# A change to a kernel

A Trainium2 kernel in Tile. Each change is traced through the code before it is run; then its result is given, and at the end why.

## The inputs

From the reference program:

~~~python
D_MODEL = 1024
BATCH = 1
SEQ = 512
DEPTH = 1
MEM_LEN = 256
EPS = 1e-6
ATT_HEAD_DIM = 64
ATT_WIDTH = D_MODEL // 2
ATT_HEADS = ATT_WIDTH // ATT_HEAD_DIM
DILATED_CONFIGS = ((128, 1), (512, 4), (2048, 16))
ATT_BLOCK = 128
ROPE_THETA = 500000.0
ROPE_DIM = ATT_HEAD_DIM // 4
M_WIDTH = D_MODEL - ATT_WIDTH
M_HEADS = 4
M_HEAD_DIM = M_WIDTH // M_HEADS
CONV_WIDTH = 4
M_CHUNK = 128
IN_WIDTH = 3 * ATT_WIDTH + 3 * M_WIDTH + 2 * M_HEADS
MIX_WIDTH = ATT_WIDTH + M_WIDTH
X_HEADS = 4
X_HEAD_DIM = 64
X_WIDTH = X_HEADS * X_HEAD_DIM
N_GROUPS = 4
EXPERTS_PER_GROUP = 4
N_EXPERTS = N_GROUPS * EXPERTS_PER_GROUP
TOP_K = 2
EXPERT_FF = 512
MOE_BLOCK = 128
DEPTH_2 = 2
GRID_W = 64
NA_HEADS = 8
NA_HEAD_DIM = 64
NA_WIDTH = NA_HEADS * NA_HEAD_DIM
NA_ROWS = 8
NA_COLS = 16
Q_BLOCK_COLS = 16
KEY_BAND_COLS = Q_BLOCK_COLS + NA_COLS
N_COL_BLOCKS = GRID_W // Q_BLOCK_COLS
F_GROUPS = 4
F_GROUP_DIM = 128
F_WIDTH = F_GROUPS * F_GROUP_DIM
D_FF = 2816
RMS_EPS = 1e-6
def setup_inputs(seed=0):
    out = dict(first_inputs(seed))
    for name, value in second_inputs(seed + 1).items():
        if name != "x":
            out[name + "_2"] = value
    return out
def setup_inputs(seed=0):
    import zlib
    import numpy as np
    out = dict(_drawn_inputs(seed))
    spreads = {}
    factors = {'b_i': 64.0,
     'g_mhn': 3.216,
     'skip_m': 2.984,
     'g_cross': 6.892,
     'g_mem': 6.278,
     'b_router_g': 33.408,
     'b_router_e': 26.032,
     'mix_gate_bias_2': 2.873,
     'g_ffn': 8.0}
    for name, (base, spread) in spreads.items():
        noise = np.random.default_rng([zlib.crc32(name.encode()), seed]).standard_normal(out[name].shape)
        drawn = base * np.exp(spread * noise) if base else spread * noise
        out[name] = __import__('jax').numpy.asarray(drawn.astype(out[name].dtype))
    for name, factor in factors.items():
        out[name] = (out[name] * factor).astype(out[name].dtype)
    return out
~~~

## The kernel

This version passes the check below. Parts that the changes do not touch are left out, as marked.

~~~python
import math
from contextlib import ExitStack
import numpy as np
import concourse.bacc as bacc
import concourse.bass as bass
import concourse.tile as tile
from concourse import mybir
from concourse._compat import with_exitstack
from concourse.bass_utils import run_bass_kernel_spmd
F32 = mybir.dt.float32
F32R = mybir.dt.float32r
I32 = mybir.dt.int32
# ... lines 13 to 15 left out
PSUM = bass.MemoryType.PSUM
DRAM = bass.MemoryType.DRAM
P = 128
T = 512
NB = T // P
D = 1024
KD = D // P
EPS = 1e-6
HALF = 512
MEM = 256
NH = 4
NE = 16
FF = 512
CAP = 96
OVF = 9
NRAW = 12
D_FF = 2816
KF = D_FF // P
# ... lines 34 to 36 left out
GV = dict(
    g_mix=0, g_cross=1, g_ffn=2, g_final=3, g_mem=4, ffn1_0=5, ffn1_1=6, mix_0=7, mix_1=8,
    ffn2_0=9, ffn2_1=10, final_2=11,
)
@with_exitstack
def tile_two_blocks(ctx, tc, a, out):
    nc = tc.nc
    pe, act, dve, pool, sp = nc.tensor, nc.scalar, nc.vector, nc.gpsimd, nc.sync
    base = ctx.enter_context(tc.tile_pool(name="base", bufs=1))
    first = ctx.enter_context(ExitStack())
    wp = first.enter_context(tc.tile_pool(name="wp", bufs=1, side="right"))
# ... lines 48 to 50 left out
    gvec = base.tile([P, len(GV) * KD], F32, name="gvec")
    mhalf = base.tile([P, 1], F32, name="mhalf")
    zeroc = base.tile([P, 1], F32, name="zeroc")
    onec = base.tile([P, 1], F32, name="onec")
# ... lines 55 to 60 left out
    def f32(ap):
        return ap.bitcast(F32)
    def split(hi, lo, src):
        act.copy(hi, src)
        dve.tensor_tensor(lo, src, f32(hi), op=ALU.subtract)
    def rsqrt(out_, ssq, scale):
        dve.tensor_scalar(out_, ssq, scale, EPS, op0=ALU.mult, op1=ALU.add)
        n = out_.shape[1]
        pool.tensor_tensor(out_, out_, mhalf.to_broadcast([P, n]), op=ALU.pow)
    lo_eng = [dve]
    def load_w(src, n, pl=None, eng=None):
        raw = (pl or wp).tile([P, n], F32, name="wraw", tag="wraw", bufs=NRAW if pl else 2)
        sp.dma_start(raw, src)
        hi = wp.tile([P, n], F32R, name="whi", tag="whi", bufs=3)
        act.copy(hi, raw)
        lo = wp.tile([P, n], F32R, name="wlo", tag="wlo", bufs=3)
        (eng or lo_eng[0]).tensor_tensor(lo, raw, f32(hi), op=ALU.subtract)
        return hi, lo
    def mm3(ps, lh, ll, rh, rl, first, last, more=False):
        pe.matmul(ps, lh, rh, start=first, stop=False, skip_group_check=more)
        pe.matmul(ps, lh, rl, start=False, stop=False, skip_group_check=more)
        pe.matmul(ps, ll, rh, start=False, stop=last, skip_group_check=more)
    def dense(ps, src, xs, kt, m=P, start=True, stop=True):
        for c0 in range(0, kt, 8):
            kc = min(8, kt - c0)
            hi, lo = load_w(src[:, c0 * m : (c0 + kc) * m], kc * m)
# ... lines 87 to 90 left out
    def drain(g):
        for _ in g:
            pass
    def merge(*gs):
        live = [[0.0, c, g] for g, c in gs]
# ... lines 96 to 110 left out
    def g_dense(pp, jobs, xs, tag="mm", bufs=None, n=T):
        ws = weights([(src, D) for src, _ in jobs])
        for _, evac in jobs:
            hi, lo = next(ws)
            ps = pp.tile([P, n], F32, name="mm", tag=tag, bufs=bufs)
# ... lines 116 to 122 left out
    def g_tok(pp, src, xs, nb, r, evac, bufs=None):
        ws = [load_w(src[c], 1024) for c in range(2)]
        for i in range(nb):
            ps = pp.tile([P, 256], F32, name="mm", tag="mm", bufs=bufs)
            for k in range(KD):
                hi, lo = ws[k // 4]
                w = slice(k % 4 * 256, k % 4 * 256 + 256)
                lh, ll = xs(k, i)
                mm3(ps, lh, ll, hi[:, w], lo[:, w], k == 0, k == KD - 1)
                if k % 4 == 3:
                    yield 12 * 256 / 2400
            c = r[:, i : i + 1]
            for j in range(2):
                hi, lo, src_ = evac(i, j, ps[:, j * P : (j + 1) * P])
                act.activation(hi, src_, AF.Copy, scale=c)
                dve.scalar_tensor_tensor(lo, src_, c, f32(hi), op0=ALU.mult, op1=ALU.subtract)
    class Values:
        def __init__(self, sb, nb, hi=None):
            if hi is None:
                hi = sb.tile([P, nb, 2, 3, 64], F32R, name="vh", tag="vh")
            self.t = [hi, sb.tile([P, nb, 2, 3, 64], F32R, name="vl", tag="vl")]
            for t in self.t:
                pool.memset(f32(t[:, :, :, 1, :]), 0.0)
        def evac(self, i, j, ps):
            hi, lo = (t[:, i, j, 0:3:2, :] for t in self.t)
# ... lines 148 to 162 stand in the diff
                sq_eng.tensor_tensor(dst, src, src, op=ALU.mult)
            if self.n:
                add_eng.tensor_tensor(self.acc, self.acc, dst, op=ALU.add)
            self.n += 1
        def g_stats(self, ps_pool, wide=True, tag="at", bufs=None):
            nb = self.nt // P
            col = ps_pool.tile([P, 8], F32, name="ncol", tag=tag, bufs=bufs)
            for i in range(nb):
                pe.matmul(
                    col[:, i : i + 1], self.acc[:, i * P : (i + 1) * P], onec, start=True, stop=True
                )
            self.r = self.pl.tile([P, nb], F32, name="rcol", tag="rcol", bufs=3)
            rsqrt(self.r, col[:, :nb], 1.0 / D)
            yield 0.7
            if wide:
                self.B = spread(ps_pool, self.r, self.nt, self.pl, tag, bufs)
                yield 0.9
# ... lines 180 to 195 stand in the diff
        c = GV[name] * KD + j
        return gvec[:, c : c + 1]
    class Operand:
        def __init__(self, n=T, pl=None, tag="xo", bufs=2):
            pl = pl or wp
            self.h = pl.tile([P, KD, n], F32R, name="xh", tag=tag, bufs=bufs)
            self.l = pl.tile([P, KD, n], F32R, name="xl", tag=tag, bufs=bufs)
        def put(self, j, src, g):
            act.activation(self.h[:, j, :], src, AF.Copy, scale=g)
            dve.scalar_tensor_tensor(
                self.l[:, j, :], src, g, f32(self.h[:, j, :]), op0=ALU.mult, op1=ALU.subtract
            )
        def cols(self, k):
            return self.h[:, k, :], self.l[:, k, :]
        def blk(self, k, i):
            s = slice(i * P, (i + 1) * P)
            return self.h[:, k, s], self.l[:, k, s]
    def residual(j, ps, scale, xo, norm, g):
        if scale == 1.0:
# ... lines 215 to 222 left out
    def g_attend(sb, ps, qk, vals, j, spans, mask, evac):
        nkb = max(k0 + n for k0, n in spans)
        order = range(nkb) if spans[0][1] == nkb or spans[-1][1] == nkb else (0, 3, 1, 2)
# ... lines 226 to 251 left out
        def turn(hh, i):
# ... lines 253 to 262 left out
            ph, pl = pts[hh]
            split(ph[:, k0 : k0 + nk, qs], pl[:, k0 : k0 + nk, qs], pt)
            return 0.125 * nk
        def values(hh):
            if hh == 0:
                box.append(ps.tile([P, T], F32, name="o", tag="at"))
            o, (ph, pl) = box[0], pts.pop(hh)
            cost = 0.0
            for b in order:
                qi = [i for i, (k0, nk) in enumerate(spans) if k0 <= b < k0 + nk]
                qs = slice(qi[0] * P, (qi[-1] + 1) * P)
                vh, vl = vals.head(j, hh, b)
                first, last = hh == 0 and b == 0, hh == 1 and b == order[-1]
                mm3(o[:, qs], vh, vl, ph[:, b, qs], pl[:, b, qs], first, last)
# ... lines 277 to 280 left out
        units = [(hh, i) for hh in range(2) for i in range(len(spans))]
        lag = 2
        steps = []
        for n in range(len(units) + lag + 1):
            if n < len(units):
                steps.append((scores, units[n]))
            m = n - lag - 1
            if m >= 0 and units[m][1] == len(spans) - 1:
                steps.append((values, units[m][:1]))
            if lag <= n < len(units) + lag:
                steps.append((turn, units[n - lag]))
        for f, args in steps:
            yield f(*args)
# ... lines 294 to 305 stand in the diff
        for j in range(0, KD, 2):
            mem = sb.tile([P, 2, MEM], F32, name="mem", tag="ya", bufs=4)
            sp.dma_start(mem, a["memT"][:, j : j + 2, :])
            for k in range(2):
                mop.put(j + k, mem[:, k, :], gcol("g_mem", j + k))
                mnorm.add(mem[:, k, :], dve)
        kx = []
        mr = {}
        def kx_evac(pst):
            z = sb.tile([P, MEM], F32, name="z", tag="t1")
            dve.tensor_tensor(z, pst, mr["B"], op=ALU.mult)
            h = kvp.tile([P, MEM], F32R, name="kxh", tag="kxh", bufs=2)
            l = kvp.tile([P, MEM], F32R, name="kxl", tag="kxl", bufs=2)
            split(h, l, z)
            kx.append((h, l))
        def x_in():
            for j in range(KD):
                xt = sb.tile([P, T], F32, name="xt", tag=("ym" if j < 4 else "qk"), bufs=4 if j < 4 else 8)
                sp.dma_start(xt, a["xT"][:, j, :])
                yield 1.3
                xo.put(j, xt, gcol("g_mix", j))
# ... lines 327 to 334 left out
        drain(merge((k_mem(), 5.2), (x_in(), 10.4)))
        vx = Values(kvp, 2)
        drain(g_tok(ps, a["w_xv"], mop.blk, 2, mr["c"], vx.evac, bufs=2))
        rcol, rB = norm.stats(ps)
# ... lines 339 to 366 left out
        dve.tensor_tensor(tsin, tsin, rB, op=ALU.mult)
        dve.tensor_tensor(tcos, tcos, rB, op=ALU.mult)
# ... lines 369 to 377 left out
        def rope(dst, scale):
            def evac(pst):
# ... lines 380 to 385 left out
                hl = [sb.tile([P, T], F32R, name="qk", tag="qk", bufs=8) for _ in range(2)]
# ... lines 387 to 389 left out
        ya = [sb.tile([P, T], F32, name="ya", tag="ya", bufs=4) for _ in range(4)]
# ... lines 391 to 411 left out
            pg = ps.tile([36, T], F32, name="mm", tag="mm", bufs=2)
# ... lines 413 to 492 left out
                pq = ps.tile([P, T], F32, name="mm", tag="mm", bufs=2)
# ... lines 494 to 576 left out
        drain(a_dense(0, qk[0]))
        for j in range(4):
            if j == 0:
                drain(gates())
                drain(gate_cols())
            drain(merge((a_att(j, qk[j]), 9.3), (m_dense(j), 20.7 if j % 2 == 0 else 10.4)))
            if j < 3:
                drain(merge((m_heads(j), 11), (a_dense(j + 1, qk[j + 1]), 10.4 if j % 2 == 0 else 20.7)))
            else:
                drain(merge((m_heads(j), 11), (w_out_a(), 15.6)))
# ... lines 587 to 594 left out
        norm = Norm()
        xo = Operand()
# ... lines 597 to 603 left out
            xt = sb.tile([P, T], F32, name="xt", tag="xt", bufs=2)
# ... lines 605 to 622 left out
    erp = est.enter_context(tc.tile_pool(name="erp", bufs=1))
    with ExitStack() as st:
        sb = st.enter_context(tc.tile_pool(name="xsb", bufs=1))
        ps = st.enter_context(tc.tile_pool(name="xps", bufs=6, space=PSUM))
        rcol, rB = norm.stats(ps)
# ... lines 628 to 639 left out
        jobs = [(a["w_xq"][j], q_evac(qx[j])) for j in range(2)]
# ... lines 641 to 644 left out
        drain(g_dense(ps, jobs[:1], xo.cols, bufs=2))
        drain(merge((x_att(0), 9.7), (g_dense(ps, jobs[1:], xo.cols, bufs=2), 5.2)))
        drain(x_att(1))
        norm = Norm()
        xo = Operand()
        for j in range(KD):
            pst = ps.tile([P, T], F32, name="mm", tag="mm", bufs=2)
# ... lines 652 to 657 left out
    with ExitStack() as st:
        sb = st.enter_context(tc.tile_pool(name="esb", bufs=1))
        ps = st.enter_context(tc.tile_pool(name="eps", bufs=4, space=PSUM))
        rcol, _ = norm.stats(ps)
# ... lines 662 to 704 left out
        dve.tensor_tensor(gex, glog, bc(gmax.unsqueeze(2), NB, 4), op=ALU.subtract)
# ... lines 706 to 751 left out
        ends = sm("ends", NE)
        dve.tensor_tensor_scan(ends, nbk, zz, 0.0, op0=ALU.add, op1=ALU.add)
        dve.tensor_tensor(tab, ends, nbk, op=ALU.subtract)
# ... lines 755 to 759 left out
        dve.tensor_tensor(rowm, rowm, bc(tab.unsqueeze(1), NB, NE), op=ALU.mult)
        dve.tensor_tensor(rowm, rowm, bc(ecap.unsqueeze(1), NB, NE), op=ALU.add)
# ... lines 762 to 770 left out
        for c, ao, at in ((0, a1, at1), (1, a2, at2)):
# ... lines 772 to 774 left out
        for c, at in ((0, at1), (1, at2)):
# ... lines 776 to 814 left out
            xe = sb.tile([CAP, D], F32, name="xe", tag="xe", bufs=2)
# ... lines 816 to 849 left out
            py = [ps.tile([CAP, 512], F32, name="py", tag="at") for _ in range(2)]
# ... lines 851 to 865 left out
        for e in range(NE + 1):
            w13 = [(a[w][e, f], 1024, erp) for w in ("w1", "w3") for f in range(4)] if e < NE else []
            w2 = [(a["w2"][e - 1, k], D, erp) for k in range(4)] if e else []
            srcs += w13[:6] + w2 + w13[6:]
        ws = weights(srcs, 2)
        xes = [gather(idx[:, e : e + 1]) for e in range(2)]
        pgu, g = None, None
        for e in range(NE + 1):
            if e < NE:
                xh = turn_x(xes[e])
# ... lines 876 to 891 left out
        with tc.For_i(0, nov, 1) as ob:
# ... lines 893 to 906 left out
            xh = turn_x(gather(oix[:, 0:1]))
            one = bass.ds(eid, 1)
            ws = weights(
                [
                    (a[w][one, f].rearrange("e p n -> (e p) n"), 1024, erp)
                    for w in ("w1", "w3", "w2")
                    for f in range(4)
                ]
            )
            pn = gu()
            for p_ in pn:
# ... lines 918 to 923 stand in the diff
                y2 = wp.tile([P, 2, 2, D], F32, name="y2", tag="xo", bufs=2)
            ys.append(y2[:, i % 2])
            sp.dma_start(
                ys[i], y_dram[2 * P * i : 2 * P * (i + 1)].rearrange("(p c) d -> p c d", c=2)
            )
        for i in range(NB):
            yy = ys[i]
            y = yy[:, 0, :]
            act.activation(y, y, AF.Copy, scale=wt1[:, i : i + 1])
            dve.scalar_tensor_tensor(
                y, yy[:, 1, :], wt2[:, i : i + 1], y, op0=ALU.mult, op1=ALU.add
            )
            for c in range(2):
                pt = ps.tile([P, 4, P], F32, name="pt", tag="at")
                for k in range(4):
                    kk_ = 4 * c + k
# ... lines 940 to 950 stand in the diff
        l = w2.tile([P, 512], F32R, name="wlo", tag="wlo", bufs=8)[:, :n]
        act.copy(h, src)
# ... lines 953 to 959 stand in the diff
        raw = load_raw(src)
        n_ = src.shape[-1]
        hl = [half(raw[:, c : min(c + 512, n_)]) for c in range(0, n_, 512)]
        def cols(c, n):
            h, l = hl[c // 512]
            return h[:, c % 512 : c % 512 + n], l[:, c % 512 : c % 512 + n]
        return cols
    def weights2(srcs, lag=1):
        ahead = []
        for i in range(len(srcs) + lag):
            if i < len(srcs):
                ahead.append(load_w2(srcs[i]))
            if i >= lag:
                yield ahead.pop(0)
    def g_dense2(pp, jobs, xs, kt=KD, bufs=None, after=None):
        ws = weights2([src for src, _ in jobs])
        for n, (_, evac) in enumerate(jobs):
            w = next(ws)
            ps = pp.tile([P, T], F32, name="mm", tag="mm", bufs=bufs)
# ... lines 979 to 985 left out
    def g_tok2(pp, src, xs, nb, norm, evac, bufs=None, after=None):
        ws = [load_w2(src[c]) for c in range(2)]
        for i in range(nb):
            ps = pp.tile([P, 256], F32, name="mm", tag="mm", bufs=bufs)
# ... lines 990 to 993 left out
            if after is not None:
                next(after, None)
            c = norm.r[:, i : i + 1]
            for j in range(2):
                hi, lo, src_ = evac(i, j, ps[:, j * P : (j + 1) * P])
                act.activation(hi, src_, AF.Copy, scale=c)
                dve.scalar_tensor_tensor(lo, src_, c, f32(hi), op0=ALU.mult, op1=ALU.subtract)
    class Operand2(Operand):
        def __init__(self):
            self.h = op.tile([P, 7, 4, 256], F32R, name="xh", tag="op")
            self.l = op.tile([P, 7, 4, 256], F32R, name="xl", tag="op")
            h, l = (t.rearrange("p a b c -> p (a b c)") for t in (self.h, self.l))
            n = KD * T
            self.h, self.l = (t[:, :n].rearrange("p (k n) -> p k n", k=KD) for t in (h, l))
            self.rest = [h[:, n + i * T : n + (i + 1) * T] for i in range(6)]
            self.rest += [l[:, n + i * T : n + (i + 1) * T] for i in range(2)]
            self.vals = l[:, n + 2 * T : n + 2 * T + NB * 384].rearrange(
                "p (b j s d) -> p b j s d", b=NB, j=2, s=3
            )
    class Winograd:
        B11, T1, T2, T3, T4, B21, B22 = range(7)
# ... lines 1015 to 1154 stand in the diff
        dve.scalar_tensor_tensor(x[:, j, :], ps, scale, x[:, j, :], op0=ALU.mult, op1=ALU.add)
        if norm is not None:
            norm.add(x[:, j, :])
    PAIRED = (0, 4, 1, 5, 2, 6, 3, 7)
    def ffn(w_i, w_o, norm, xo, gnext):
# ... lines 1160 to 1233 stand in the diff
            ps = st.enter_context(tc.tile_pool(name="nps", bufs=6, space=PSUM))
            wz = a["mix_w_in"][l]
            stats = norm.g_stats(ps)
            def hl_pair(name):
                return [sb.tile([P, T], F32R, name=name, tag="ring", bufs=16) for _ in range(2)]
            yn = [xo.rest[2 * j : 2 * j + 2] for j in range(4)]
            yf = []
            with ExitStack() as st2:
                at = st2.enter_context(tc.tile_pool(name="atb", bufs=1))
                cw = at.tile([P, 256], F32, name="cw")
                sp.dma_start(cw, a["dft_c"])
                cwh = at.tile([P, 256], F32R, name="cwh")
                cwl = at.tile([P, 256], F32R, name="cwl")
                split(cwh, cwl, cw)
                spans = [(0, 2), (0, 3), (1, 3), (2, 2)]
                soff = [0, 256, 256, 640]
                qk = [[] for _ in range(4)]
                vals = {}
                def q_evac(dst, sc):
                    def evac(pst):
                        z = sb.tile([P, T], F32, name="z", tag="ring", bufs=16)
                        dve.scalar_tensor_tensor(z, pst, sc, norm.B, op0=ALU.mult, op1=ALU.mult)
                        hl = hl_pair("qk")
# ... lines 1257 to 1298 left out
                drain(g_v(0, stats))
                drain(stats)
                drain(g_qk(0))
                drain(merge((g_att(0), 9.3), (g_qk(1), 10.4)))
                drain(merge((g_att(1), 9.3), (g_qk(2), 10.4)))
                drain(g_v(1))
                drain(merge((g_att(2), 9.3), (g_qk(3), 10.4)))
                drain(merge((g_att(3), 9.3), (g_u(), 20.7)))
# ... lines 1307 to 1338 left out
            for d in range(KD):
                gen = g_dense2(
                    ps, [(wz[12 + 8 * s + d], gate_evac(s, d)) for s in range(2)], xo.cols, bufs=2
                )
                drain(gen)
                ga, gf = gates[-2:]
                for src, ys, g in ((a["na_w_out"][l], yn, ga), (a["f_w_out"][l], yf, gf)):
                    def evac(pst, g=g):
                        dve.scalar_tensor_tensor(g, g, 1.0, pst, op0=ALU.add, op1=ALU.mult)
                    drain(g_dense2(ps, [(src[d], evac)], lambda k: ys[k], 4, bufs=2))
                pool.tensor_tensor(ga, ga, gf, op=ALU.add)
                gs.append(ga)
            go = []
            for d in range(KD):
                go.append(hl_pair("go"))
                split(*go[d], gs[d])
            nrm = Norm()
            xn = Winograd()
            ws = weights2([a["mix_w_o"][l, j] for j in PAIRED])
            for j in PAIRED:
                w = next(ws)
                pst = ps.tile([P, T], F32, name="mm", tag="mm", bufs=2)
# ... lines 1361 to 1368 stand in the diff
        if a.get("stop") == 4 + 3 * l:
            sp.dma_start(out, x)
            return
        norm, xo = mixer(l, norm, xo, f"ffn2_{l}")
        if a.get("stop") == 5 + 3 * l:
            sp.dma_start(out, x)
            return
        norm, xo = ffn(
            a["ffn2_w_in"][l], a["ffn2_w_out"][l], norm, xo, f"ffn1_{l + 1}" if l + 1 < L2 else None
        )
    with tc.tile_pool(name="lps", bufs=2, space=PSUM) as ps:
        rcol, rB = norm.stats(ps)
        for j in range(KD):
            dve.scalar_tensor_tensor(
                x[:, j, :], x[:, j, :], gcol("final_2", j), rB, op0=ALU.mult, op1=ALU.mult
            )
            sp.dma_start(out[:, j, :], x[:, j, :])
def _stat(w):
    *lead, k, f = w.shape
    n = len(lead)
# ... lines 1389 to 1405 left out
def _strip_index():
# ... lines 1407 to 1409 left out
    for j, keys in ((0, (0, 1)), (1, (0, 1, 2)), (3, (2, 3))):
        for m in keys:
            q = 16 * j + qc[:, None]
            k = 16 * m + kc[None, :]
            ws = np.clip(q - 8, 0, 48)
# ... lines 1415 to 1543 left out
~~~

## The check

Each version is built for the chip and then run in the instruction-level simulator with its race detector on. The run must end, and the outputs must be finite and agree with the reference within bounds. A version can fail by a data race, a semaphore race, a deadlock, NaN or inf, wrong values, a read of memory that it has not written, or a refusal by the build. The simulator fills memory that was never written with NaN and refuses most reads of bytes that still belong to an earlier tile. Tile gives a tile its slot at its first write; tiles of one tag take their slots in the order in which the code first writes them, while other ready work may be reordered; a deadlock over slots is found when the kernel is built. The race detector takes semaphore waits and drains, with what follows from them, as order. Queue order serves between TensorE's matmuls and transposes, except in the row-tile case below; on another engine it does not order a compute instruction's write after an earlier compute instruction's read, whatever the distance. It also counts as data races, when nothing orders them, two engines on one PSUM bank and 32-partition quadrant, reads included; two matmuls from different row tiles of one tiling mode into one bank and quadrant; and two Pool instructions in which different Q7 cores both read or both write the same 16 partitions, the cores being counted from each operand's start partition. A wait on an engine's compute instruction covers its earlier compute instructions. Most reads of SBUF or PSUM bytes last written under another tensor's name are refused, padding included.

## Change 1, to the kernel above

~~~diff
--- before.py
+++ after.py
@@ -148,15 +148,17 @@
             return hi, lo, ps.rearrange("p (s d) -> p s d", s=2)
         def head(self, j, hh, b):
             return [t[:, b, j, hh : hh + 2, :].rearrange("p s d -> p (s d)") for t in self.t]
+    norms = [wp]
     class Norm:
-        def __init__(self, nt=T, pl=base):
-            self.nt, self.pl = nt, pl
-            self.acc = pl.tile([P, nt], F32, name="acc", tag="acc", bufs=2)
+        def __init__(self, nt=T, pl=None, acc=None):
+            pl = pl or norms[0]
+            self.nt, self.pl, self.bufs = nt, pl, 2 if pl is wp else 1
+            self.acc = acc or pl.tile([P, nt], F32, name="acc", tag="acc")
             self.n = 0
         def add(self, src, sq_eng=None, add_eng=pool, g=1.0):
             dst = self.acc
             if self.n:
-                dst = self.pl.tile([P, self.nt], F32, name="sq", tag="sq", bufs=2)
+                dst = self.pl.tile([P, self.nt], F32, name="sq", tag="sq", bufs=self.bufs)
             if sq_eng is None:
                 act.activation(dst, src, AF.Square, scale=g)
             else:
@@ -180,16 +182,16 @@
         def stats(self, ps_pool, wide=True):
             drain(self.g_stats(ps_pool, wide))
             return (self.r, self.B) if wide else self.r
-    def spread(ps_pool, r, nt, pl, tag="at", bufs=None):
+    def spread(ps_pool, r, nt, pl, tag="at", bufs=None, out_=None):
         nb = nt // P
-        diag = pl.tile([P, nt], F32, name="diag", tag="sq", bufs=2)
+        diag = pl.tile([P, nt], F32, name="diag", tag="sq", bufs=2 if pl is wp else 1)
         for i in range(nb):
             dve.tensor_scalar(
                 diag[:, i * P : (i + 1) * P], ident, r[:, i : i + 1], None, op0=ALU.mult
             )
         bc = ps_pool.tile([P, nt], F32, name="rb", tag=tag, bufs=bufs)
         pe.matmul(bc, ones, diag, start=True, stop=True)
-        rB = pl.tile([P, nt], F32, name="rB", tag="rB", bufs=2)
+        rB = out_ or pl.tile([P, nt], F32, name="rB", tag="rB")
         act.copy(rB, bc)
         return rB
     def gcol(name, j):
@@ -294,12 +296,13 @@
     h_dram = dram.tile([T, D], F32, name="h_dram")
     y_dram = dram.tile([2 * T + 1, D], F32, name="y_dram")
     x_dram = dram.tile([P, KD, T], F32, name="x_dram")
+    colsum = base.tile([P, NB, 2], F32, name="colsum")
     kvx = ctx.enter_context(ExitStack())
     kvp = kvx.enter_context(tc.tile_pool(name="kvp", bufs=1, side="right"))
     with ExitStack() as st:
         sb = st.enter_context(tc.tile_pool(name="mixsb", bufs=1))
         ps = st.enter_context(tc.tile_pool(name="mixps", bufs=6, space=PSUM))
-        mnorm = Norm(MEM)
+        mnorm = Norm(MEM, sb)
         mop = Operand(MEM, sb, "pT", 2)
         norm = Norm()
         xo = Operand()
@@ -918,6 +921,11 @@
                 up(ws, p_, xh, range(4))
             down(ws, turn_g(glu(pn)), oox[:, 0:1])
             dve.tensor_scalar(obase, obase, float(CAP), None, op0=ALU.add)
+        cols = ps.tile([P, NB, 2], F32, name="cols", tag="mm")
+        one_g2 = sb.tile([P, KD, 2], F32, name="one_g2")
+        gf = gvec[:, GV["g_final"] * KD : GV["g_final"] * KD + KD]
+        dve.memset(one_g2, 1.0)
+        dve.tensor_tensor(one_g2[:, :, 1], gf, gf, op=ALU.mult)
         ys = []
         for i in range(NB):
             if i % 2 == 0:
@@ -940,11 +948,17 @@
                     pe.transpose(pt[:, k, :], y[:, kk_ * P : (kk_ + 1) * P], ident)
                 xs = x[:, 4 * c : 4 * c + 4, i * P : (i + 1) * P]
                 dve.tensor_tensor(xs, pt, xs, op=ALU.add)
+            sq = sb.tile([P, KD, P], F32, name="sqx", tag="xe", bufs=2)
+            act.activation(sq, x[:, :, i * P : (i + 1) * P], AF.Square)
+            for j in range(KD):
+                pe.matmul(cols[:, i, :], sq[:, j, :], one_g2[:, j, :], start=j == 0, stop=j == KD - 1)
+        dve.tensor_copy(colsum, cols)
     est.close()
     first.close()
     op = ctx.enter_context(tc.tile_pool(name="op", bufs=2))
     w2 = ctx.enter_context(tc.tile_pool(name="w2", bufs=1))
     fp = ctx.enter_context(tc.tile_pool(name="fp", bufs=1))
+    norms[0] = fp
     def half(src, eng=None):
         n = src.shape[-1]
         h = w2.tile([P, 512], F32R, name="whi", tag="whi", bufs=8)[:, :n]
@@ -953,7 +967,7 @@
         (eng or dve).tensor_tensor(l, src, f32(h), op=ALU.subtract)
         return h, l
     def load_raw(src):
-        raw = w2.tile([P, 1024], F32, name="wraw", tag="wraw", bufs=3)[:, : src.shape[-1]]
+        raw = w2.tile([P, 1024], F32, name="wraw", tag="wraw", bufs=4)[:, : src.shape[-1]]
         sp.dma_start(raw, src)
         return raw
     def load_w2(src):
@@ -1015,140 +1029,183 @@
         def __init__(self):
             self.h = op.tile([P, 7, 4, 256], F32R, name="th", tag="op")
             self.l = op.tile([P, 7, 4, 256], F32R, name="tl", tag="op")
-        def put(self, q, g):
-            xl, xh, gl, gh = x[:, q, :], x[:, q + 4, :], g(q), g(q + 4)
-            f = fp.tile([P, 7, 256], F32, name="f", tag="f")
-            dve.tensor_scalar(f[:, 0], xl[:, :256], gl, None, op0=ALU.mult)
-            dve.tensor_scalar(f[:, 5:7].rearrange("p a n -> p (a n)"), xh, gh, None, op0=ALU.mult)
-            dve.scalar_tensor_tensor(
-                f[:, 1], xl[:, 256:], gl, f[:, 0], op0=ALU.mult, op1=ALU.subtract
-            )
-            dve.scalar_tensor_tensor(
-                f[:, 3], xl[:, 256:], gl, f[:, 6], op0=ALU.mult, op1=ALU.subtract
-            )
-            dve.tensor_tensor(f[:, 2], f[:, 6], f[:, 1], op=ALU.subtract)
-            dve.tensor_tensor(f[:, 4], f[:, 5], f[:, 2], op=ALU.subtract)
-            act.copy(self.h[:, :, q, :], f)
-            dve.tensor_tensor(self.l[:, :, q, :], f, f32(self.h[:, :, q, :]), op=ALU.subtract)
+            self.f = {}
+        def part(self, c, q, src, g):
+            h, l = self.h[:, c, q, :], self.l[:, c, q, :]
+            act.activation(h, src, AF.Copy, scale=g)
+            dve.scalar_tensor_tensor(l, src, g, f32(h), op0=ALU.mult, op1=ALU.subtract)
+        def put(self, j, g):
+            q = j % 4
+            x1, x2 = x[:, j, :256], x[:, j, 256:]
+            if j < 4:
+                f = self.f[q] = fp.tile([P, 5, 256], F32, name="f", tag="f")
+                self.part(self.B11, q, x1, g)
+                dve.tensor_scalar(f[:, 0], x2, g, None, op0=ALU.mult)
+                dve.scalar_tensor_tensor(f[:, 1], x1, g, f[:, 0], op0=ALU.mult, op1=ALU.subtract)
+                self.part(self.T1, q, f[:, 1], -1.0)
+                return
+            f = self.f.pop(q)
+            dve.scalar_tensor_tensor(f[:, 2], x2, g, f[:, 1], op0=ALU.mult, op1=ALU.add)
+            dve.scalar_tensor_tensor(f[:, 4], x1, g, f[:, 2], op0=ALU.mult, op1=ALU.subtract)
+            self.part(self.B21, q, x1, g)
+            dve.scalar_tensor_tensor(f[:, 3], x2, g, f[:, 0], op0=ALU.mult, op1=ALU.subtract)
+            split(self.h[:, 2:5, q, :], self.l[:, 2:5, q, :], f[:, 2:5])
+            self.part(self.B22, q, x2, g)
         def col(self, c, q):
             return self.h[:, c, q, :], self.l[:, c, q, :]
-    def g_winograd(ps, sb, units, xt):
-        def prep(u):
-            r1, r2 = (load_raw(src) for src in units[u][:2])
-            a11, a12, a21, a22 = r1[:, :512], r1[:, 512:], r2[:, :512], r2[:, 512:]
-            s = sb.tile([P, 4, 512], F32, name="s", tag="S")
-            pool.tensor_tensor(s[:, 0], a21, a22, op=ALU.add)
-            pool.tensor_tensor(s[:, 1], s[:, 0], a11, op=ALU.subtract)
-            pool.tensor_tensor(s[:, 2], a12, s[:, 1], op=ALU.subtract)
-            pool.tensor_tensor(s[:, 3], a21, a11, op=ALU.subtract)
-            w = {}
-            yield w
-            for name, src in (
-                ("a11", a11), ("a12", a12), ("s1", s[:, 0]), ("s2", s[:, 1]), ("s4", s[:, 2]),
-                ("a22", a22), ("s3", s[:, 3]),
-            ):
-                w[name] = half(src)
-                yield w
-        def product(acc, a, c, first):
-            for q in range(4):
-                w = slice(q * P, (q + 1) * P)
-                bh, bl = xt.col(c, q)
-                mm3(
-                    acc, a[0][:, w], a[1][:, w], bh, bl, first and q == 0, q == 3, not first
+    class Unit:
+        def __init__(self, src, col, ev, n=4, near=False):
+            self.src, self.col, self.ev, self.n, self.near = src, col, ev, n, near
+        def load(self):
+            form = "p (q h n) -> p h q n" if self.near else "p (h q n) -> p h q n"
+            self.a = []
+            for src in self.src:
+                v = load_raw(src).rearrange(form, h=2, n=P)
+                self.a += [v[:, 0], v[:, 1]]
+            a11, a12, a21, a22 = self.a
+            self.t = [a11, None, None, a12, None, None, a22]
+            self.w = [None] * 7
+        def add(self, sb, k):
+            a11, a12, a21, a22 = self.a
+            to, p, q, o = (
+                (1, a21, a22, ALU.add), (2, self.t[1], a11, ALU.subtract),
+                (4, a12, self.t[2], ALU.subtract), (5, a11, a21, ALU.subtract),
+            )[k]
+            t = sb.tile([P, 512], F32, name="s", tag="S", bufs=4)
+            self.t[to] = t[:, : self.n * P].rearrange("p (q n) -> p q n", n=P)
+            pool.tensor_tensor(self.t[to], p, q, op=o)
+        def split(self, i):
+            h, l = (
+                w2.tile([P, 512], F32R, name=t, tag=t, bufs=8)[:, : self.n * P].rearrange(
+                    "p (q n) -> p q n", n=P
                 )
-        def snap(acc, tag):
-            t = sb.tile([P, 256], F32, name="snap", tag=tag, bufs=2)
-            act.copy(t, acc)
-            return t
-        prev = None
-        nxt = prep(0)
-        cur = next(nxt)
+                for t in ("whi", "wlo")
+            )
+            split(h, l, self.t[i])
+            self.w[i] = h, l
+    def winograd_order(n, starts, early):
+        order, pend, u = [], None, 0
+        while u < n:
+            tail = [(pend, 6)] if pend is not None else []
+            if u in starts and u + 1 < n:
+                v = u + 1
+                order += [(u, 0)] + [(u, 3), (v, 0), (v, 3)] * early + [(u, 1)] + tail
+                order += [(v, 0)] * (not early) + [(v, 1), (u, 2)] + [(u, 3)] * (not early)
+                order += [(u, 4), (u, 5), (v, 2), (u, 6)] + [(v, 3)] * (not early)
+                order += [(v, 4), (v, 5)]
+                early = False
+                u = v
+            else:
+                order += [(u, 0), (u, 1)] + tail + [(u, i) for i in range(2, 6)]
+            pend = u
+            u += 1
+        return order + [(pend, 6)]
+    def g_winograd(ps, sb, units, starts, early=False):
         W_ = Winograd
-        for u in range(len(units) + 1):
-            for _ in nxt:
-                pass
-            if u == len(units):
-                product(prev[0], prev[1]["a22"], W_.T4, False)
-                prev[2].c21(prev[0])
-                yield 1.3
-                return
-            w, ev = cur, units[u][2]
-            if u + 1 < len(units):
-                nxt = prep(u + 1)
-                cur = next(nxt)
+        n = len(units)
+        order = winograd_order(n, starts, early)
+        comp = (W_.B11, W_.T1, W_.T2, W_.B21, W_.B22, W_.T3, W_.T4)
+        bank = ("X", "Y", "X", "Z", "Y", "X", "X")
+        fresh = (True, True, False, True, False, False, False)
+        acc, snaps = {}, {}
+        at = {p: k for k, p in enumerate(order)}
+        jobs = [[] for _ in order]
+        for u in range(n):
+            jobs[max(0, at[u, 0] - 7)].append(units[u].load)
+            free = at[u - 2, 6] if u > 1 else 0
+            for k in range(4):
+                jobs[max(0, at[u, 1] - 6 + k, free)].append(lambda u=u, k=k: units[u].add(sb, k))
+        def prep(k):
+            if k < len(order):
+                for job in jobs[k]:
+                    job()
+                u, i = order[k]
+                units[u].split(i)
+        def product(u, i):
+            t, un = bank[i], units[u]
+            if fresh[i]:
+                acc[u, t] = ps.tile([P, 256], F32, name="wa", tag=t, bufs=2)
+            h, l = un.w[i]
+            for q in range(un.n):
+                mm3(acc[u, t], h[:, q], l[:, q], *un.col(comp[i], q), fresh[i] and q == 0,
+                    q == un.n - 1, not fresh[i])
+            ev, v = un.ev, acc[u, t]
+            if i <= 2:
+                snaps[u, i] = s = sb.tile([P, 256], F32, name="snap", tag=f"snap{i}", bufs=1 if i == 2 else 2)
+                act.copy(s, v)
+            elif i == 3:
+                ev.c11(v, snaps[u, 0])
+            elif i == 4:
+                ev.c12(v, snaps[u, 2])
+            elif i == 5:
+                ev.c22(v, snaps[u, 1])
             else:
-                nxt = iter(())
-            xa = ps.tile([P, 256], F32, name="xa", tag="X", bufs=2)
-            ya = ps.tile([P, 256], F32, name="ya", tag="Y", bufs=2)
-            za = ps.tile([P, 256], F32, name="za", tag="Z", bufs=1)
-            next(nxt, None)
-            product(xa, w["a11"], W_.B11, True)
-            p1 = snap(xa, "p1")
-            yield 1.3
-            next(nxt, None)
-            product(ya, w["s1"], W_.T1, True)
-            p5 = snap(ya, "p5")
-            yield 1.3
-            if prev is not None:
-                next(nxt, None)
-                product(prev[0], prev[1]["a22"], W_.T4, False)
-                prev[2].c21(prev[0])
-                yield 1.3
-            next(nxt, None)
-            product(xa, w["s2"], W_.T2, False)
-            u2 = snap(xa, "u2")
-            yield 1.3
-            next(nxt, None)
-            product(za, w["a12"], W_.B21, True)
-            ev.c11(za, p1)
-            yield 1.3
-            next(nxt, None)
-            product(ya, w["s4"], W_.B22, False)
-            ev.c12(ya, u2)
-            yield 1.3
-            next(nxt, None)
-            product(xa, w["s3"], W_.T3, False)
-            ev.c22(xa, p5)
-            prev = (xa, w, ev)
-            yield 1.3
+                ev.c21(v)
+        lead = 7
+        for k in range(lead):
+            prep(k)
+        yield None
+        for k, (u, i) in enumerate(order):
+            prep(k + lead)
+            product(u, i)
+            yield u, i
     xo = Winograd()
     gg = base.tile([P, KD], F32, name="gg")
     c0, c1 = GV["g_final"] * KD, GV["ffn1_0"] * KD
     dve.tensor_tensor(gg, gvec[:, c0 : c0 + KD], gvec[:, c1 : c1 + KD], op=ALU.mult)
-    for q in range(4):
-        xo.put(q, lambda j: gg[:, j : j + 1])
+    with tc.tile_pool(name="xw", bufs=1) as sb:
+        b = [[sb.tile([P, 4, 256], F32, name=f"b{r}{c}") for c in range(2)] for r in range(2)]
+        t1, t2, t3, t4 = (sb.tile([P, 4, 256], F32, name=f"t{i}") for i in range(4))
+        def scaled(c):
+            for j in range(KD):
+                v = b[j // 4][c][:, j % 4, :]
+                src = x[:, j, c * 256 : c * 256 + 256]
+                if j % 2:
+                    act.activation(v, src, AF.Copy, scale=gg[:, j : j + 1])
+                else:
+                    dve.tensor_scalar(v, src, gg[:, j : j + 1], None, op0=ALU.mult)
+        def part(c, src, eng):
+            act.copy(xo.h[:, c], src)
+            eng.tensor_tensor(xo.l[:, c], src, f32(xo.h[:, c]), op=ALU.subtract)
+        scaled(0)
+        part(xo.B11, b[0][0], pool)
+        part(xo.B21, b[1][0], pool)
+        scaled(1)
+        dve.tensor_tensor(t1, b[0][1], b[0][0], op=ALU.subtract)
+        pool.tensor_tensor(t3, b[1][1], b[0][1], op=ALU.subtract)
+        part(xo.T1, t1, dve)
+        dve.tensor_tensor(t2, b[1][1], t1, op=ALU.subtract)
+        part(xo.T2, t2, dve)
+        part(xo.B22, b[1][1], dve)
+        part(xo.T3, t3, pool)
+        dve.tensor_tensor(t4, b[1][0], t2, op=ALU.subtract)
+        part(xo.T4, t4, dve)
     class Folded:
         def g_stats(self, ps, wide=True, tag="at", bufs=None):
-            n1, n2 = Norm(), Norm()
-            for j in range(KD):
-                n1.add(x[:, j, :])
-                n2.add(x[:, j, :], add_eng=dve, g=gcol("g_final", j))
-            yield 0.0
-            drain(n1.g_stats(ps, False, tag, bufs))
-            rf = n1.r
-            yield 0.7
-            col = ps.tile([P, 8], F32, name="ncol", tag=tag, bufs=bufs)
-            for i in range(NB):
-                pe.matmul(
-                    col[:, i : i + 1], n2.acc[:, i * P : (i + 1) * P], onec, start=True, stop=True
-                )
-            q = base.tile([P, NB], F32, name="rcol", tag="rcol", bufs=3)
+            rf, q = (fp.tile([P, NB], F32, name="rcol", tag="rcol", bufs=3) for _ in range(2))
+            rsqrt(rf, colsum[:, :, 0], 1.0 / D)
             dve.tensor_tensor(q, rf, rf, op=ALU.mult)
-            dve.tensor_tensor(q, q, col[:, :NB], op=ALU.mult)
+            dve.tensor_tensor(q, q, colsum[:, :, 1], op=ALU.mult)
             rsqrt(q, q, 1.0 / D)
             dve.tensor_tensor(q, q, rf, op=ALU.mult)
-            yield 0.7
-            self.B = spread(ps, q, T, base, tag, bufs)
-            rfB = spread(ps, rf, T, base, tag, bufs)
+            yield 0.0
+            self.B = spread(ps, q, T, fp, tag, bufs)
+            yield 0.9
+            self.rf = self.sb.tile([P, T], F32, name="rfB", tag="h", bufs=8)
+            spread(ps, rf, T, fp, tag, bufs, self.rf)
+            yield 0.9
+        def scale(self):
             for j in range(KD):
                 dve.scalar_tensor_tensor(
-                    x[:, j, :], x[:, j, :], gcol("g_final", j), rfB, op0=ALU.mult, op1=ALU.mult
+                    x[:, j, :], x[:, j, :], gcol("g_final", j), self.rf, op0=ALU.mult, op1=ALU.mult
                 )
-            yield 1.8
+                yield
     norm = Folded()
     if a.get("stop") == 3:
-        with tc.tile_pool(name="sps", bufs=2, space=PSUM) as ps:
+        with tc.tile_pool(name="sps", bufs=2, space=PSUM) as ps, tc.tile_pool(name="ssb") as sb:
+            norm.sb = sb
             drain(norm.g_stats(ps))
+            drain(norm.scale())
         sp.dma_start(out, x)
         return
     def residual2(j, ps, norm, scale=0.5):
@@ -1160,74 +1217,117 @@
         with ExitStack() as st:
             sb = st.enter_context(tc.tile_pool(name="fsb", bufs=1))
             ps = st.enter_context(tc.tile_pool(name="fps", bufs=1, space=PSUM))
-            hs = {}
+            norm.sb = sb
+            stats = norm.g_stats(ps, tag="at", bufs=2)
+            hs = [[] for _ in range(KF // 2)]
+            keep = {}
             class Glu:
                 def __init__(self, f):
                     self.f = f
+                def c11(self, z, p1):
                     self.g = sb.tile([P, T], F32, name="g", tag="g", bufs=2)
-                    self.u = sb.tile([P, 256], F32, name="u", tag="u", bufs=2)
-                def c11(self, z, p1):
                     dve.tensor_tensor(self.g[:, :256], z, p1, op=ALU.add)
                 def c12(self, y, u2):
                     dve.tensor_tensor(self.g[:, 256:], y, u2, op=ALU.add)
                 def c22(self, x_, p5):
-                    dve.tensor_tensor(self.u, x_, p5, op=ALU.add)
-                    if self.f == 0:
-                        drain(stats)
+                    self.u = sb.tile([P, T], F32, name="u", tag="u")
+                    dve.tensor_tensor(self.u[:, 256:], x_, p5, op=ALU.add)
+                    if self.f:
+                        self.act()
+                def act(self):
                     g, rB = self.g, norm.B
                     dve.tensor_tensor(g, g, rB, op=ALU.mult)
                     act.activation(g, g, AF.Silu)
                     pool.tensor_tensor(g, g, rB, op=ALU.mult)
                 def c21(self, x_):
+                    act.copy(self.u[:, :256], x_)
+                    if self.f == 0:
+                        drain(stats)
+                        self.act()
+                def finish(self):
+                    q, odd = divmod(self.f, 2)
                     g = self.g
-                    dve.tensor_tensor(g[:, :256], g[:, :256], x_, op=ALU.mult)
-                    dve.tensor_tensor(g[:, 256:], g[:, 256:], self.u, op=ALU.mult)
-                    hl = [sb.tile([P, T], F32R, name="h", tag="h", bufs=22) for _ in range(2)]
-                    split(*hl, g)
-                    hs[self.f] = hl
-            stats = norm.g_stats(ps, tag="at", bufs=1)
-            units = [(w_i[f], w_i[KF + f], Glu) for f in range(KF)]
-            class Lazy:
-                def __init__(self, f):
-                    self.f, self.o = f, None
-                def __getattr__(self, name):
-                    if self.o is None:
-                        self.o = Glu(self.f)
-                    return getattr(self.o, name)
-            gen = g_winograd(ps, sb, [(a_, b_, Lazy(f)) for f, (a_, b_, _) in enumerate(units)], xo)
-            ends = [8, 16, KF]
-            f0 = 0
-            done = 0
-            nrm, xn = None, None
-            for e in ends:
-                steps = 7 * (e + 1) - 1 if e < KF else 7 * KF
-                while done < steps:
-                    next(gen)
-                    done += 1
-                    if done in (2, 4, 6):
-                        next(stats, None)
-                last = e == KF
-                if last:
-                    drain(gen)
-                    nrm = Norm()
-                    if gnext:
-                        xn = Operand2() if gnext.startswith("mix") else Winograd()
-                order = PAIRED if last else range(KD)
-                ws = weights2([w_o[j][:, f0 * P : e * P] for j in order])
-                for j in order:
-                    w = next(ws)
-                    pst = ps.tile([P, T], F32, name="mm", tag="mm", bufs=2)
-                    for f in range(f0, e):
-                        mm3(pst, *w((f - f0) * P, P), *hs[f], f == f0, f == e - 1)
-                    residual2(j, pst, nrm)
-                    if last and gnext:
-                        if isinstance(xn, Winograd):
-                            if j >= 4:
-                                xn.put(j - 4, lambda j: gcol(gnext, j))
-                        else:
-                            xn.put(j, x[:, j, :], gcol(gnext, j))
-                f0 = e
-        return nrm, xn
+                    dve.tensor_tensor(g, g, self.u, op=ALU.mult)
+                    if not odd:
+                        hs[q] = [
+                            sb.tile([P, 7, 256], F32R, name="h", tag="h", bufs=8) for _ in range(2)
+                        ]
+                        f = keep["f"] = fp.tile([P, 5, 256], F32, name="f", tag="f")
+                        act.copy(f[:, 0], g[:, 256:])
+                        dve.tensor_tensor(f[:, 1], g[:, 256:], g[:, :256], op=ALU.subtract)
+                        h, l = hs[q]
+                        split(h[:, 0], l[:, 0], g[:, :256])
+                        split(h[:, 1], l[:, 1], f[:, 1])
+                        return
+                    f = keep["f"]
+                    h, l = hs[q]
+                    dve.tensor_tensor(f[:, 2], g[:, 256:], f[:, 1], op=ALU.subtract)
+                    dve.tensor_tensor(f[:, 3], g[:, 256:], f[:, 0], op=ALU.subtract)
+                    dve.tensor_tensor(f[:, 4], g[:, :256], f[:, 2], op=ALU.subtract)
+                    split(h[:, 2:5], l[:, 2:5], f[:, 2:5])
+                    b2 = g.rearrange("p (a n) -> p a n", a=2)
+                    split(h[:, 5:7], l[:, 5:7], b2)
+            class Out:
+                def __init__(self, d, last):
+                    self.d, self.last = d, last
+                def plus(self, hi, half_, *vs):
+                    v = x[:, self.d + 4 * hi, half_ * 256 : half_ * 256 + 256]
+                    for t in vs:
+                        dve.scalar_tensor_tensor(v, t, 0.5, v, op0=ALU.mult, op1=ALU.add)
+                def done(self, j):
+                    if self.last:
+                        nrm.add(x[:, j, :])
+                        if gnext:
+                            xn[0].put(j, *((x[:, j, :],) if plain else ()), gcol(gnext, j))
+                def c11(self, z, p1):
+                    self.plus(0, 0, z, p1)
+                def c12(self, y, u2):
+                    self.plus(0, 1, y, u2)
+                    self.done(self.d)
+                def c22(self, x_, p5):
+                    self.plus(1, 1, x_, p5)
+                def c21(self, x_):
+                    self.plus(1, 0, x_)
+                    self.done(self.d + 4)
+            plain = gnext is not None and gnext.startswith("mix")
+            nrm, xn = Norm(), [None]
+            glus = [Glu(f) for f in range(KF)]
+            units, starts, f0 = [], {0}, 0
+            for f in range(KF):
+                units.append(Unit((w_i[f], w_i[KF + f]), xo.col, glus[f]))
+                for e in (4, 10, 16, KF):
+                    if f == min(e + 1, KF - 1):
+                        if e == KF:
+                            starts.add(len(units))
+                            first_out = len(units)
+                        q0 = f0 // 2
+                        for d in range(4):
+                            units.append(
+                                Unit(
+                                    [w_o[j][:, f0 * P : e * P] for j in (d, d + 4)],
+                                    lambda c, q, q0=q0: [t[:, c] for t in hs[q0 + q]],
+                                    Out(d, e == KF), (e - f0) // 2, True,
+                                )
+                            )
+                        f0 = e
+            scale = norm.scale() if isinstance(norm, Folded) else None
+            gen = g_winograd(ps, sb, units, starts, isinstance(norm, Folded))
+            next(gen)
+            due = None
+            for u, i in gen:
+                if (u, i) in ((0, 4), (1, 2), (1, 3)):
+                    next(stats, None)
+                ev = units[u].ev
+                if i == 6 and isinstance(ev, Glu):
+                    due = ev
+                if due is not None and (i == 4 or due.f == KF - 1):
+                    due.finish()
+                    due = None
+                if isinstance(norm, Folded) and 2 <= u < 6 and i in (0, 3):
+                    next(scale)
+                if u == first_out and i == 0 and gnext:
+                    xn[0] = Operand2() if plain else Winograd()
+        return nrm, xn[0]
     def mixer(l, norm, xo, gnext):
         with ExitStack() as st:
             sb = st.enter_context(tc.tile_pool(name="nsb", bufs=1))
@@ -1361,8 +1461,7 @@
                 for k in range(KD):
                     mm3(pst, *w(k * P, P), *go[k], k == 0, k == KD - 1)
                 residual2(j, pst, nrm)
-                if j >= 4:
-                    xn.put(j - 4, lambda j: gcol(gnext, j))
+                xn.put(j, gcol(gnext, j))
         return nrm, xn
     for l in range(L2):
         norm, xo = ffn(a["ffn1_w_in"][l], a["ffn1_w_out"][l], norm, xo, f"mix_{l}")
~~~

### Trace

1. Hunks in order.
 - `Norm`/`spread`: tags acc, sq, rB, rcol move from `base` to `wp`, later `fp`, mostly one slot each; `out_` added.
 - Mix phase: `colsum` in `base`; `mnorm` in `sb`.
 - Expert phase: `cols` (PSUM, tag mm), `one_g2`, `sqx` (tag xe), matmuls of squares.
 - `norms[0] = fp`; wraw 3 to 4 slots.
 - `Winograd.put` per j; `Unit`, `winograd_order`, new `g_winograd` (X, Y, Z two slots each, S four slots, snap0..2).
 - Pool `xw` builds the first operand; `Folded` reads `colsum`.
 - `ffn`: `hs` of 7×256 tiles (tag h, 8 slots), `Out` units replace the mm loop.
 - `mixer`: `xn.put(j, ...)`.

2. One-slot `Norm` tags. Can a second acc need the slot while the first is live? acc is last read by the matmuls in `g_stats`, at the start of a phase; the next `Norm` is created later, or, in `ffn`, is created early but first written in `Out.done` on the last chunk. A tile takes its slot at its first write, so the order holds. rB is last read by the last `Glu.act`, before the next phase's `spread`. Closed.

3. `cols`. Four groups of 8 matmuls write `cols[:, i, :]`, two columns each, in one bank. Each `start` clears the bank's written bits and leaves the data, as the Trainium skill's PSUM page states, and group i is finished before i+1 starts. Output is [128 tokens, 2]: sums of x² and g²x². `one_g2` is set to 1.0 by memset, then column 1 is overwritten before use. `sqx` is 4096 B, the same as `xe`. The eps pool has 4 slots by default: at 4 + mm 4 = 8 banks. Whether another tag exists there is in left-out lines.

4. `Folded`. `rsqrt(rf, colsum[:,:,0], 1/D)`, then q = rf²·colsum1, rsqrt, times rf: the same algebra as the removed lines. Pool touches only SBUF here, since `rsqrt` reads `colsum` with DVE and gives Pool only `out_` and `mhalf`.

5. Winograd signs. Removed code had T3 = B12−B22 with s3 = a21−a11; new is B22−B12 with `(5, a11, a21, subtract)`. Both flip. In `put`, f1 = B11−B12 = −T1, stored through scale −1.0; f2 = B22+f1 = T2; f4 = B21−T2; f3 = B22−B12. `split(self.h[:, 2:5...])` puts them at T2, T3, T4 = 2, 3, 4. `xw` gives the same values. `comp` (B11,T1,T2,B21,B22,T3,T4) matches `t` (a11,s1,s2,a12,s4,s3,a22). In `finish`, even f supplies B1 and odd f B2; `near` splits w_o columns as f = 2q+h. Consistent.

6. Order, first trips. With early, order is (0,0),(0,3),(1,0),(1,3),(0,1),(1,1),(0,2),(0,4),(0,5),(1,2),(0,6),(1,4),(1,5),(2,0),(2,1),(1,6). Does the S tag lock? jobs[0] writes s1, s2, s4 of unit 0 and s1 of unit 1: four slots. s2 of unit 1 waits for s1(0), freed by split (0,1) at index 4, whose whi slot is one of the first 8. s3(0) then waits for a release by split (1,1) or (0,2), both of which hold their inputs. No cycle.

7. wraw: units 0 and 1 fill four slots; load(2) waits for split (0,6) at 10 at the latest, before (2,0) at 13. At the second start p = at[34,0]: (34,0),(34,1),(33,6),(35,0). Unit 35's raws need unit 33's, released at p+2, before (35,0) at p+3. Its adds are put at max(..., at[33,6]) = p+2, and s1(35), needed at p+4, takes the slot s1(34) freed at p+1. whi: `prep(k+7)` precedes product k, 8 live of 8. Closed.

8. PSUM. X, Y, Z, at: 2 each = 8 banks. X lives from (u,0) to (u,6); (u+2,0) always follows (u,6), and (35,0) follows (33,6). Y: (36,1) follows (34,4). snap2 has one slot: (34,4) reads it before (35,2) writes. Products 2, 5 and 6 accumulate with no start onto bits set by product 0 in that tile's own bank.

9. Slots of h. Units: GLU 0–5, out 6–9, GLU 10–15, out 16–19, GLU 20–25, out 26–29, GLU 30–33, out 34–37. hs[5] is written at (15,4) with q2..q4 live: 8 slots. hs[8] at (25,4): q5..q8, 8. rfB takes one slot until the eighth `next(scale)` at (5,3); by then only q0 and q1 exist. The first x update is (6,3), after scaling. Closed.

10. Last trip. (34,0) and (34,1) read components 0 and 1 of hs[8..10], written by f=20's finish at (33,4). f=21 finishes at once after (33,6), before (34,2). Tag f has one slot: `keep["f"]` ends there; put(0) at (34,4) takes it, put(4) at (34,6) releases it, put(1) comes at (35,4). The xn op slots follow the last xo read at (33,6).

11. g has two slots, u one: f=0 finishes at (1,4); u(1) is taken at (1,5); g(2) at (2,3). `drain(stats)` runs in (0,6), before `Glu.act` of f=1 at (1,5), so norm.B exists.

12. Space in `ffn`, bytes: x 16384, op 57344, w2 32768+16384 = 49152, fp 6144+5120 = 11264, sb 57344+8192+5120+4096+2048 = 76800. Sum 210944. The usable figure is about 212,800, leaving about 1,900. It appears to fit, by about 200 bytes; some `base` lines are left out.

13. Operands: `plus` has one PSUM input (z, y or x_), snaps being SBUF; Pool works on SBUF alone; matmul N is 256 or 2. `Unit.split` calls the enclosing `split`, since class names are not in method scope. `out_ or pl.tile` relies on a tile being truthy, which no printed line contradicts.

14. Forecast: no race or slot cycle was found. The riskiest new access is (34,0)–(34,2) on hs[10], closed by `due.f == KF - 1` and finish at (33,4). The remaining doubt is the tight SBUF sum. A pass is expected.

Verdict before the run: it passes the check (chance of passing: 75 in 100).

### Result

The version passed the check.

## Why change 1 passed

A near version deadlocked:

~~~text
DeadlockException: Deadlock detected!
Tile wraw_7445 (needed by I-7446, InstDMACopy from kernel.py::960) is waiting for a slot of tag 'wraw' (without tag= or offset=, a tile's tag is its name) of pool 'w2' (bufs=4); all of that tag's slots are held by wraw_7425, wraw_7427, wraw_7429, wraw_7431.
If the tiles on a line above must be live at the same time, raise bufs= for their tag or give some of them another tag.
  line 1614, in kernel: with tile.TileContext(nc) as tc:
~~~

From that version to this one (the hunks that bear on the fault; 9 others are left out):

~~~diff
--- before.py
+++ after.py
@@ -1079,6 +1090,9 @@
             if u in starts and u + 1 < n:
                 v = u + 1
-                order += [(u, 0), (u, 1)] + tail + [(v, 0), (v, 1), (u, 2), (u, 3), (u, 4), (u, 5)]
-                order += [(v, 2), (u, 6), (v, 3), (v, 4), (v, 5)]
+                order += [(u, 0)] + [(u, 3), (v, 0), (v, 3)] * early + [(u, 1)] + tail
+                order += [(v, 0)] * (not early) + [(v, 1), (u, 2)] + [(u, 3)] * (not early)
+                order += [(u, 4), (u, 5), (v, 2), (u, 6)] + [(v, 3)] * (not early)
+                order += [(v, 4), (v, 5)]
+                early = False
                 u = v
             else:
@@ -1087,36 +1101,25 @@
             u += 1
         return order + [(pend, 6)]
-    def g_winograd(ps, sb, units, starts):
+    def g_winograd(ps, sb, units, starts, early=False):
         W_ = Winograd
         n = len(units)
-        order = winograd_order(n, starts)
+        order = winograd_order(n, starts, early)
         comp = (W_.B11, W_.T1, W_.T2, W_.B21, W_.B22, W_.T3, W_.T4)
         bank = ("X", "Y", "X", "Z", "Y", "X", "X")
         fresh = (True, True, False, True, False, False, False)
         acc, snaps = {}, {}
-        added = set()
-        def add(u, k):
-            if u < n and (u, k) not in added:
-                added.add((u, k))
-                units[u].add(sb, k)
-        loaded = set()
-        def load(u):
-            if u < n and u not in loaded:
-                loaded.add(u)
-                units[u].load()
+        at = {p: k for k, p in enumerate(order)}
+        jobs = [[] for _ in order]
+        for u in range(n):
+            jobs[max(0, at[u, 0] - 7)].append(units[u].load)
+            free = at[u - 2, 6] if u > 1 else 0
+            for k in range(4):
+                jobs[max(0, at[u, 1] - 6 + k, free)].append(lambda u=u, k=k: units[u].add(sb, k))
         def prep(k):
-            if k >= len(order):
-                return
-            u, i = order[k]
-            load(u)
-            if i == 0:
-                load(u + 1)
-            need = {1: 0, 2: 1, 4: 2, 5: 3}.get(i)
-            if need is not None:
-                for k_ in range(need + 1):
-                    add(u, k_)
-            if 0 < i < 5:
-                add(u + 1, i - 1)
-            units[u].split(i)
+            if k < len(order):
+                for job in jobs[k]:
+                    job()
+                u, i = order[k]
+                units[u].split(i)
         def product(u, i):
             t, un = bank[i], units[u]
~~~

The easiest place to break is the shared order of the slots of tags `wraw` (4) and `S` (4) in `g_winograd`.

The near version shows it. Its order begins (0,0), (0,1), (1,0), (1,1), (0,2). `prep` of (0,0) loads units 0 and 1, filling four `wraw` slots. At (1,0), `if i == 0: load(u + 1)` loads unit 2; counting ids from `wraw_7425`, that is `wraw_7445` and I-7446. At (1,1), `add(u + 1, i - 1)` makes s1 of unit 2 the third `S` tile, ahead of s2 of unit 0, added at (0,2). Tiles of one tag are first written in code order, so s2(0) waits for s1(2), s1(2) for unit 2's raws, those for a slot of unit 0, and unit 0's raws for s2(0), which reads a11. The message names only the `wraw` wait; the `S` half is read from the code.

Now `free = at[u - 2, 6] if u > 1 else 0` with `max(0, at[u, 1] - 6 + k, free)` puts unit 2's first add at index 10. All eight adds of units 0 and 1 come in `jobs[0]` to `jobs[2]`. What still holds unit 0's raws, up to split (0,6), needs no later `S` tile. The rule is Tile's slot order; the build decides it.

On a chip. No chip run of this version is shown, and a pass in the simulator leaves that open.

The trace in hindsight. The forecast was right. Steps 6 and 7 decided it, but only in part. They found no slot cycle, and step 7 used the `at[33,6]` bound at the second start. Neither placed the adds of unit 2, where the near version locked, and step 14 named hs[10] as the riskiest access instead.

Step 6 is false at "jobs[0] writes s1, s2, s4 of unit 0 and s1 of unit 1". With at[1,1] = 5, k = 1 gives 5 - 6 + 1 = 0, so s2 of unit 1 is there too: five writes for four slots. Its next sentence lets that write wait, so no cycle follows. Step 10 is too wide at "written by f=20's finish": that finish writes components 0 and 1 of hs[10] only, those of hs[8] and hs[9] being written earlier, by the finishes of f=16 and f=18, so its conclusion stands.

Steps 3 and 12 rested partly on left-out lines; the pass settles that the PSUM banks and SBUF fit. It also settles step 13's `out_ or pl.tile`.

To carry over. When a prefetch schedule is reordered over two slot-limited tags, list each tag's first writes in code order and check that no later unit's tile stands ahead of a write that must free the slot its own load waits for.
